# A change to a kernel

A Trainium2 kernel in Tile. Each change is traced through the code before it is run; then its result is given, and at the end why.

## The inputs

From the reference program:

~~~python
D_MODEL = 2048
BATCH = 1
SEQ = 512
DEPTH = 1
N_MIXERS = 4
HEAD_DIM = 64
N_HEADS = D_MODEL // HEAD_DIM
N_KV_HEADS = N_HEADS // 4
GQA_GROUP = N_HEADS // N_KV_HEADS
WINDOW = 128
Q_BLOCK = 128
DIFF_HEADS = D_MODEL // (2 * HEAD_DIM)
DIFF_V_DIM = 2 * HEAD_DIM
HGRN_HEAD_DIM = 128
HGRN_HEADS = D_MODEL // HGRN_HEAD_DIM
HGRN_CHUNK = 64
IDX_HEADS = 16
IDX_DIM = 64
TOPK_MAX = 256
D_FF = 5632
CONV_WIDTH = 3
NUM_BUCKETS = 32
MAX_DISTANCE = 128
RMS_EPS = 1e-6
N_SWA = len(range(0, DEPTH, N_MIXERS))
N_DIFF = len(range(1, DEPTH, N_MIXERS))
N_HGRN = len(range(2, DEPTH, N_MIXERS))
N_DSA = len(range(3, DEPTH, N_MIXERS))
SWA_SPLITS = (N_HEADS * HEAD_DIM, N_KV_HEADS * HEAD_DIM, N_KV_HEADS * HEAD_DIM)
SWA_IN = sum(SWA_SPLITS)
DIFF_SPLITS = (DIFF_HEADS * 2 * HEAD_DIM, DIFF_HEADS * 2 * HEAD_DIM, DIFF_HEADS * DIFF_V_DIM)
DIFF_IN = sum(DIFF_SPLITS)
HGRN_IN = 4 * HGRN_HEADS * HGRN_HEAD_DIM
DSA_IN = sum(DSA_SPLITS)
_drawn_inputs = setup_inputs
def setup_inputs(seed: int = 0) -> dict:
    key = jax.random.key(seed)
    ks = jax.random.split(key, 20)
    f32 = jnp.float32
    def dense(k, shape, fan_in):
        return jax.random.normal(k, shape, f32) * fan_in ** -0.5
    return {
        'x': jax.random.normal(ks[0], (BATCH, SEQ, D_MODEL), f32),
        'rel_bias_table': 0.3 * jax.random.normal(ks[1], (NUM_BUCKETS, N_HEADS), f32),
        'hgrn_lb_logits': 0.5 * jax.random.normal(ks[2], (DEPTH, HGRN_HEADS * HGRN_HEAD_DIM), f32),
        'norm_g': 1.0 + 0.02 * jax.random.normal(ks[3], (DEPTH, 4, D_MODEL), f32),
        'ffn_w_up': dense(ks[4], (DEPTH, D_MODEL, 2 * D_FF), D_MODEL),
        'ffn_conv': dense(ks[5], (DEPTH, CONV_WIDTH, 2 * D_FF), CONV_WIDTH),
        'ffn_w_down': dense(ks[6], (DEPTH, D_FF, D_MODEL), D_FF),
        'swa_w_in': dense(ks[7], (N_SWA, D_MODEL, SWA_IN), D_MODEL),
        'swa_w_out': dense(ks[8], (N_SWA, N_HEADS * HEAD_DIM, D_MODEL), N_HEADS * HEAD_DIM),
        'swa_sinks': 0.5 * jax.random.normal(ks[9], (N_SWA, N_HEADS), f32),
        'diff_w_in': dense(ks[10], (N_DIFF, D_MODEL, DIFF_IN), D_MODEL),
        'diff_w_out': dense(ks[11], (N_DIFF, DIFF_HEADS * DIFF_V_DIM, D_MODEL), DIFF_HEADS * DIFF_V_DIM),
        'diff_lambda': 0.1 * jax.random.normal(ks[12], (N_DIFF, 4, HEAD_DIM), f32),
        'diff_subln_g': 1.0 + 0.02 * jax.random.normal(ks[13], (N_DIFF, DIFF_V_DIM), f32),
        'hgrn_w_in': dense(ks[14], (N_HGRN, D_MODEL, HGRN_IN), D_MODEL),
        'hgrn_w_out': dense(ks[15], (N_HGRN, HGRN_HEADS * HGRN_HEAD_DIM, D_MODEL), HGRN_HEADS * HGRN_HEAD_DIM),
        'hgrn_norm_g': 1.0 + 0.02 * jax.random.normal(ks[16], (N_HGRN, HGRN_HEAD_DIM), f32),
        'dsa_w_in': dense(ks[17], (N_DSA, D_MODEL, DSA_IN), D_MODEL),
        'dsa_w_out': dense(ks[18], (N_DSA, N_HEADS * HEAD_DIM, D_MODEL), N_HEADS * HEAD_DIM),
    }
def setup_inputs(seed=0):
    import zlib
    import numpy as np
    out = dict(_drawn_inputs(seed))
    spreads = {}
    factors = {'swa_sinks': 4.139}
    for name, (base, spread) in spreads.items():
        noise = np.random.default_rng([zlib.crc32(name.encode()), seed]).standard_normal(out[name].shape)
        drawn = base * np.exp(spread * noise) if base else spread * noise
        out[name] = __import__('jax').numpy.asarray(drawn.astype(out[name].dtype))
    for name, factor in factors.items():
        out[name] = (out[name] * factor).astype(out[name].dtype)
    return out
~~~

## The kernel

This version passes the check below. Lines that stand in the diff are not repeated here, as marked.

~~~python
import math
from contextlib import ExitStack
import numpy as np
import concourse.bass as bass
import concourse.tile as tile
from concourse import mybir
from concourse._compat import with_exitstack
from concourse.masks import make_identity
F32 = mybir.dt.float32
F32R = mybir.dt.float32r
AF = mybir.ActivationFunctionType
ALU = mybir.AluOpType
PSUM = bass.MemoryType.PSUM
DRAM = bass.MemoryType.DRAM
P = 128
D = 2048
S = 512
NT = S // P
KT = D // P
DFF = 5632
NF = DFF // P
HD = 64
NH = 32
NKV = 8
WIN = 128
# ... lines 26 to 48 stand in the diff
        nc.scalar.activation(hi, src, AF.Copy)
        nc.vector.tensor_tensor(lo, src, hi.bitcast(F32), ALU.subtract)
    def weights(dram, u):
        raw = wraw.tile([P, 1024], F32, name="raw")
        nc.sync.dma_start(raw, dram[u])
        hi = wsp.tile([P, 1024], F32R, name="wh")
# ... lines 55 to 65 stand in the diff
        return tuple(t[:, k * 512:(k + 1) * 512] for t in w)
    def moving(kt, t0=0, t1=NT):
        return ah[:, t0:t1, kt, :], al[:, t0:t1, kt, :]
    def station(b, kt):
        return ah[:, b, kt, :], al[:, b, kt, :]
    def project(o, dram, u0):
        o3 = o.rearrange("p (a b) -> p a b", a=NT)
        for u in range(2):
            w = weights(dram, u0 + u)
# ... lines 75 to 80 stand in the diff
        nc.scalar.activation(v[:, 1:2], v[:, 0:1], AF.Sqrt)
        nc.vector.reciprocal(v[:, 2:3], v[:, 1:2])
        nc.vector.scalar_tensor_tensor(v[:, 3:4], v[:, 2:3], v[:, 0:1], v[:, 2:3], ALU.mult, ALU.mult)
        nc.vector.tensor_scalar(v[:, 3:4], v[:, 3:4], -0.5, 1.5, ALU.mult, ALU.add)
        nc.vector.tensor_tensor(r, v[:, 2:3], v[:, 3:4], ALU.mult)
    gc = const.tile([P, KT], F32, name="gc")
# ... lines 87 to 269 stand in the diff
    with ExitStack() as op:
        gp = op.enter_context(pool("gp", 1))
        xs = op.enter_context(pool("xs", 2))
        small = op.enter_context(pool("small2", 4))
        g1 = gp.tile([P, D], F32, name="g1")
        g2 = gp.tile([P, D], F32, name="g2")
        nc.scalar.dma_start(g1, grow[0:1, :].to_broadcast([P, D]))
        nc.scalar.dma_start(g2, grow[1:2, :].to_broadcast([P, D]))
        ss = gp.tile([P, NT, 4], F32, name="ssm")
        def evac_m(b, d, o):
            c = slice(d * 512, (d + 1) * 512)
            junk = xs.tile([P, 512], F32, name="junk")
            nc.scalar.activation(junk, o, AF.Square, accum_out=ss[:, b, d:d + 1])
            nc.vector.tensor_tensor(y[:, b, c], o, g1[:, c], ALU.mult)
        def finish_tok(b):
            s1 = small.tile([P, 4], F32, name="s1")
            nc.vector.tensor_reduce(s1[:, 0:1], ss[:, b, :], mybir.AxisListType.X, ALU.add)
            rstd(s1[:, 1:2], s1[:, 0:1], D, small)
            xt = xs.tile([P, D], F32, name="xt")
            nc.sync.dma_start(xt, x[b * P:(b + 1) * P, :])
            s2 = small.tile([P, 4], F32, name="s2")
            for h in range(2):
                c = slice(h * 1024, (h + 1) * 1024)
                nc.vector.scalar_tensor_tensor(y[:, b, c], y[:, b, c], s1[:, 1:2], xt[:, c], ALU.mult, ALU.add)
                nc.scalar.activation(xt[:, c], y[:, b, c], AF.Square, accum_out=s2[:, h:h + 1])
            nc.scalar.dma_start(x2d[b], y[:, b, :])
            nc.vector.tensor_tensor(s2[:, 2:3], s2[:, 0:1], s2[:, 1:2], ALU.add)
            rstd(s2[:, 3:4], s2[:, 2:3], D, small)
# ... lines 298 to 334 stand in the diff
        nc.scalar.activation(c, o, AF.Copy, scale=w[:, 2:3])
        nc.vector.scalar_tensor_tensor(c[:, 1:], o[:, :S - 1], w[:, 1:2], c[:, 1:], ALU.mult, ALU.add)
        nc.vector.scalar_tensor_tensor(c[:, 2:], o[:, :S - 2], w[:, 0:1], c[:, 2:], ALU.mult, ALU.add)
        return c
    def gate(f, o):
        cg = conv_half(o[0], f, 0)
        nc.scalar.activation(cg, cg, AF.Silu)
        cv = conv_half(o[1], f, 1)
        nc.vector.tensor_tensor(cv, cg, cv, ALU.mult)
        h = hp.tile([P, 2, S], F32R, name="h")
# ... lines 345 to 377 stand in the diff
            prod(o, lhs, wide(ws[k // 2], k % 2), k == 0, k == FC - 1)
        cs = slice(d * 512, (d + 1) * 512)
        if c == 0:
            nc.scalar.activation(y[:, b, cs], o, AF.Copy)
        else:
            nc.vector.tensor_tensor(y[:, b, cs], o, y[:, b, cs], ALU.add)
    def wd(c, d):
        return [weights(wdn, (c * ND + d) * 2 + u) for u in range(2)]
    def down(c):
        for d in range(ND):
            ws = wd(c, d)
# ... lines 389 to 395 stand in the diff
        up(FC * c)
        down(c - 1)
        for k in range(1, FC):
            up(FC * c + k)
    acts.close()
    fin = ctx.enter_context(pool("fin", 1))
    small = ctx.enter_context(pool("small3", 4))
    g3 = fin.tile([P, D], F32, name="g3")
    nc.scalar.dma_start(g3, grow[2:3, :].to_broadcast([P, D]))
    x2 = [fin.tile([P, D], F32, name=f"x2_{b}") for b in range(NT)]
    for b in range(NT):
        nc.sync.dma_start(x2[b], x2d[b])
    ws = [wd(NC - 1, d) for d in range(ND)]
    for b in range(NT):
        s1 = small.tile([P, 8], F32, name="s1")
        for d in range(ND):
            cs = slice(d * 512, (d + 1) * 512)
            down_group(NC - 1, b, d, ws[d])
            junk = fin.tile([P, 512], F32, name="junk", bufs=2)
            nc.scalar.activation(junk, y[:, b, cs], AF.Square, accum_out=s1[:, d:d + 1])
            nc.vector.tensor_tensor(y[:, b, cs], y[:, b, cs], g3[:, cs], ALU.mult)
        nc.vector.tensor_reduce(s1[:, 4:5], s1[:, 0:4], mybir.AxisListType.X, ALU.add)
        rstd(s1[:, 5:6], s1[:, 4:5], D, small)
        for h in range(2):
            c = slice(h * 1024, (h + 1) * 1024)
            nc.vector.scalar_tensor_tensor(x2[b][:, c], y[:, b, c], s1[:, 5:6], x2[b][:, c], ALU.mult, ALU.add)
# ... lines 422 to 428 stand in the diff
    large = np.minimum(exact + (ratio * (NBUCK - exact)).astype(np.int32), NBUCK - 1)
    bucket = np.where(n < exact, n, large)
    live = (dist >= 0) & (dist < WIN)
    onehot = ((bucket[None, :] == np.arange(NBUCK)[:, None]) & live[None, :]).astype(np.float32)
    masked = np.broadcast_to(np.where(live, 0.0, MASKED).astype(np.float32), (NH, BLEN))
    return onehot, np.ascontiguousarray(masked)
def _stationary(w):
    k, n = w.shape
    return np.ascontiguousarray(w.reshape(2, 8, P, n // P, P).transpose(3, 0, 2, 1, 4)).reshape(n // P * 2, P, 1024)
def _moving(w, group):
    k, n = w.shape
    t = w.reshape(k // (group * P), group // 2, 2, P, n // 512, 512).transpose(0, 4, 1, 3, 2, 5)
    return np.ascontiguousarray(t).reshape(-1, P, 1024)
def _layout(x, rel_bias_table, norm_g, ffn_w_up, ffn_conv, ffn_w_down, swa_w_in, swa_w_out, swa_sinks):
    x = x[0]
    win = swa_w_in[0]
    up = ffn_w_up[0].reshape(D, 2, NF, P).transpose(0, 2, 1, 3).reshape(D, 2 * DFF)
    wo = swa_w_out[0].reshape(4, 2, 4, HD, D).transpose(0, 2, 1, 3, 4).reshape(D, D)
    onehot, masked = _bucket_constants()
    return {
        "xT": np.ascontiguousarray(x.T.reshape(KT, P, S).transpose(1, 0, 2)).reshape(P, KT * S),
        "x": np.ascontiguousarray(x),
        "gcol": np.ascontiguousarray(norm_g[0, 0].reshape(KT, P).T),
        "grow": np.ascontiguousarray(norm_g[0, 1:4]),
# ... lines 453 to 462 stand in the diff
        "wdn": _moving(ffn_w_down[0], FC),
    }
def kernel(x, rel_bias_table, hgrn_lb_logits, norm_g, ffn_w_up, ffn_conv, ffn_w_down,
           swa_w_in, swa_w_out, swa_sinks, diff_w_in, diff_w_out, diff_lambda, diff_subln_g,
           hgrn_w_in, hgrn_w_out, hgrn_norm_g, dsa_w_in, dsa_w_out):
    import concourse.bacc as bacc
    from concourse.bass_utils import run_bass_kernel_spmd
    arrays = _layout(*(np.asarray(a) for a in (x, rel_bias_table, norm_g, ffn_w_up, ffn_conv, ffn_w_down,
                                                swa_w_in, swa_w_out, swa_sinks)))
    nc = bacc.Bacc("TRN2", target_bir_lowering=False, num_devices=1, dynamic_dma_scratch_size=1024)
    args = [nc.dram_tensor(f"in_{n}", a.shape, mybir.dt.from_np(a.dtype), kind="ExternalInput").ap()
            for n, a in arrays.items()]
    args.append(nc.dram_tensor("out_0", (S, D), F32, kind="ExternalOutput").ap())
    with tile.TileContext(nc) as tc:
        trunk(tc, *args)
    r = run_bass_kernel_spmd(nc, [{f"in_{n}": a for n, a in arrays.items()}], core_ids=[0])
    return r.results[0]["out_0"].reshape(1, S, D)
~~~

## The check

Each version is built for the chip and then run in the instruction-level simulator with its race detector on. The run must end, and the outputs must be finite and agree with the reference within bounds. A version can fail by a data race, a semaphore race, a deadlock, NaN or inf, wrong values, a read of memory that it has not written, or a refusal by the build. The simulator fills memory that was never written with NaN and refuses most reads of bytes that still belong to an earlier tile. Tile gives a tile its slot at its first write; tiles of one tag take their slots in the order in which the code first writes them, while other ready work may be reordered; a deadlock over slots is found when the kernel is built.

## Change 1, to the kernel above

~~~diff
--- before.py
+++ after.py
@@ -26,23 +26,25 @@
 NBUCK = 32
 EPS = 1e-6
 MASKED = -1.0e30
-BLEN = 384
+QH = P // 2
+WK = P + QH
+BLEN = 2 * P
 FC = 4
 ND = D // 512
 @with_exitstack
 def trunk(ctx, tc, xT, x, gcol, grow, table, onehot, masked, sinks, conv,
-          wk, wv, wq, wo, wup, wdn, out):
+          wkv, wq, wo, wup, wdn, out):
     nc = tc.nc
     pool = lambda name, bufs, **kw: tc.tile_pool(name=name, bufs=bufs, **kw)
     const = ctx.enter_context(pool("const", 1))
-    wraw = ctx.enter_context(pool("wraw", 3))
+    wraw = ctx.enter_context(pool("wraw", 2))
     wsp = ctx.enter_context(pool("wsp", 8))
     ps = ctx.enter_context(pool("ps", 1, space=PSUM))
     dr = ctx.enter_context(pool("dr", 1, space=DRAM))
     acts = ctx.enter_context(ExitStack())
     act = acts.enter_context(pool("act", 1))
-    def bank(tag):
-        return ps.tile([P, 512], F32, tag=tag, name=tag, bufs={"mm": 4, "sc": 2, "tp": 1, "pv": 1}[tag])
+    def bank(i):
+        return ps.tile([P, 512], F32, name=f"b{i}", bufs=1)
     ah = act.tile([P, NT, KT, P], F32R, name="ah")
     al = act.tile([P, NT, KT, P], F32R, name="al")
     def split(hi, lo, src):
@@ -55,11 +57,15 @@
         lo = wsp.tile([P, 1024], F32R, name="wl")
         split(hi, lo, raw)
         return hi, lo
+    def mm(o, l, r, start, stop):
+        tc.keep_in_program_order(nc.tensor.matmul(o, l, r, start=start, stop=stop))
+    def flip(o, src):
+        tc.keep_in_program_order(nc.tensor.transpose(o, src, ident))
     def prod(o, lhs, rhs, start, stop):
         (lh, ll), (rh, rl) = lhs, rhs
-        nc.tensor.matmul(o, lh, rh, start=start, stop=False)
-        nc.tensor.matmul(o, lh, rl, start=False, stop=False)
-        nc.tensor.matmul(o, ll, rh, start=False, stop=stop)
+        mm(o, lh, rh, start, False)
+        mm(o, lh, rl, False, False)
+        mm(o, ll, rh, False, stop)
     def cols(w, k):
         return tuple(t[:, k * P:(k + 1) * P] for t in w)
     def wide(w, k):
@@ -75,6 +81,7 @@
             for k in range(8):
                 kt = u * 8 + k
                 prod(o3, cols(w, k), moving(kt), kt == 0, kt == KT - 1)
+                yield
     def rstd(r, ss, n, work):
         v = work.tile([P, 4], F32, name="rs")
         nc.vector.tensor_scalar(v[:, 0:1], ss, 1.0 / n, EPS, ALU.mult, ALU.add)
@@ -87,183 +94,249 @@
     nc.scalar.dma_start(gc, gcol)
     ident = const.tile([P, P], F32, name="ident")
     make_identity(nc, ident)
-    sink = const.tile([P, NH], F32, name="sink")
+    sink = const.tile([P, NKV, 2], F32, name="sink")
     cw = const.tile([P, 2 * NF, 3], F32, name="cw")
-    od = dr.tile([4, P, NT, 512], F32, name="od")
+    od = dr.tile([3, 2, P, NT, 512], F32, name="od")
     ed = dr.tile([NH, BLEN], F32, name="ed")
+    rd = dr.tile([NT, P], F32, name="rd")
     with ExitStack() as att:
         one = att.enter_context(pool("one", 1))
-        kvp = att.enter_context(pool("kvp", 3))
-        sp = att.enter_context(pool("sp", 3))
-        two = att.enter_context(pool("two", 2))
-        small = att.enter_context(pool("small", 4))
-        for c in range(8):
-            r = wraw.tile([P, 1024], F32, name="raw")
-            nc.sync.dma_start(r, xT[:, c * 1024:(c + 1) * 1024])
-            for h in range(2):
-                kt = 2 * c + h
-                src = r[:, h * 512:(h + 1) * 512].rearrange("p (a b) -> p a b", a=NT)
+        rc = one.tile([P, NT], F32, name="rc")
+        rb = one.tile([P, S], F32, name="rb")
+        vs = one.tile([P, NT, NKV, P], F32R, name="vs")
+        kn = one.tile([P, 4, S], F32, name="kn")
+        pts = [one.tile([P, 2, 2, 2 * P], F32, name=f"pt{i}") for i in range(2)]
+        with ExitStack() as ph:
+            pa = ph.enter_context(pool("pa", 3))
+            def token_half(b, h, ss):
+                r = pa.tile([P, 1024], F32, name="xr")
+                nc.sync.dma_start(r, x[b * P:(b + 1) * P, h * 1024:(h + 1) * 1024])
+                nc.scalar.activation(r, r, AF.Square, accum_out=ss[:, h:h + 1])
+                if h == 1:
+                    nc.vector.tensor_tensor(ss[:, 0:1], ss[:, 0:1], ss[:, 1:2], ALU.add)
+                    rstd(rc[:, b:b + 1], ss[:, 0:1], D, pa)
+            def x_slice(kt, src):
+                src = src.rearrange("p (a b) -> p a b", a=NT)
                 nc.scalar.activation(ah[:, :, kt, :], src, AF.Copy, scale=gc[:, kt:kt + 1])
                 nc.vector.scalar_tensor_tensor(al[:, :, kt, :], src, gc[:, kt:kt + 1],
                                                ah[:, :, kt, :].bitcast(F32), ALU.mult, ALU.subtract)
-        rc = one.tile([P, NT], F32, name="rc")
-        rb = one.tile([P, S], F32, name="rb")
-        rq = one.tile([P, S], F32, name="rq")
-        def token_scales():
-            for b in range(NT):
-                ss = small.tile([P, 2], F32, name="ss")
-                for h in range(2):
-                    r = wraw.tile([P, 1024], F32, name="raw")
-                    nc.sync.dma_start(r, x[b * P:(b + 1) * P, h * 1024:(h + 1) * 1024])
-                    nc.scalar.activation(r, r, AF.Square, accum_out=ss[:, h:h + 1])
-                nc.vector.tensor_tensor(ss[:, 0:1], ss[:, 0:1], ss[:, 1:2], ALU.add)
-                rstd(rc[:, b:b + 1], ss[:, 0:1], D, small)
-            pb = bank("tp")
-            for b in range(NT):
-                nc.tensor.transpose(pb[:, b * P:(b + 1) * P], rc[:, b:b + 1].to_broadcast([P, P]), ident)
-            nc.scalar.activation(rb, pb, AF.Copy)
-            nc.vector.tensor_scalar_mul(rq, pb, HD ** -0.5)
-        def bias_rows():
-            r = wraw.tile([P, 1024], F32, name="raw")
+            r = pa.tile([P, 1024], F32, name="xr")
             oh, mk, tb = r[:NBUCK, :BLEN], r[:NH, BLEN:2 * BLEN], r[:NBUCK, 2 * BLEN:2 * BLEN + NH]
             nc.scalar.dma_start(tb, table)
             nc.scalar.dma_start(oh, onehot)
             nc.scalar.dma_start(mk, masked)
-            nc.scalar.dma_start(sink, sinks.to_broadcast([P, NH]))
-            nc.scalar.dma_start(cw, conv)
-            pe = bank("pv")
-            nc.tensor.matmul(pe[:NH, :BLEN], tb, oh, start=True, stop=True)
+            pe = bank(7)
+            mm(pe[:NH, :BLEN], tb, oh, True, True)
             nc.vector.tensor_tensor(mk, pe[:NH, :BLEN], mk, ALU.add)
             nc.scalar.dma_start(ed, mk)
-        vs = one.tile([P, NT, NKV, P], F32R, name="vs")
+            pkv = [bank(i) for i in range(8)]
+            ss = None
+            for kt in range(KT):
+                if kt == 0:
+                    for h in range(2):
+                        r = pa.tile([P, 512], F32, name="xs")
+                        nc.sync.dma_start(r, xT[:, h * 512:(h + 1) * 512])
+                        if h == 0:
+                            w = weights(wkv, 0)
+                        x_slice(h, r)
+                elif kt % 2 == 0:
+                    r = pa.tile([P, 1024], F32, name="xr")
+                    nc.sync.dma_start(r, xT[:, kt * 512:(kt + 2) * 512])
+                    for h in range(2):
+                        x_slice(kt + h, r[:, h * 512:(h + 1) * 512])
+                if kt:
+                    w = weights(wkv, kt)
+                if kt == 1:
+                    for e in range(2):
+                        nc.scalar.dma_start(sink[e * HD:(e + 1) * HD],
+                                            sinks[e:e + 1].to_broadcast([HD, 2 * NKV]).rearrange("p (j g) -> p j g", g=2))
+                    nc.scalar.dma_start(cw, conv)
+                if 4 <= kt < 12:
+                    if kt % 2 == 0:
+                        ss = pa.tile([P, 2], F32, name="ss")
+                    token_half((kt - 4) // 2, kt % 2, ss)
+                if kt == 12:
+                    nc.scalar.dma_start(rd.rearrange("b p -> p b"), rc)
+                    nc.scalar.dma_start(rb, rd.rearrange("b p -> (b p)")[None, :].to_broadcast([P, S]))
+                for i in range(4):
+                    o3 = pkv[i].rearrange("p (a b) -> p a b", a=NT)
+                    prod(o3, cols(w, i), moving(kt), kt == 0, kt == KT - 1)
+                for b in range(NT):
+                    prod(pkv[4 + b], station(b, kt), wide(w, 1), kt == 0, kt == KT - 1)
+            for i in range(4):
+                nc.vector.tensor_tensor(kn[:, i, :], pkv[i], rb, ALU.mult)
+        kvp = att.enter_context(pool("kvp", 2))
+        sp = att.enter_context(pool("sp", 3))
+        two = att.enter_context(pool("two", 2))
+        small = att.enter_context(pool("small", 4))
+        nc.gpsimd.memset(pts[0], 0.0)
+        nc.gpsimd.memset(pts[1], 0.0)
+        for b in range(NT):
+            vn = two.tile([P, 512], F32, name="qn")
+            nc.vector.tensor_scalar_mul(vn, pkv[4 + b], rc[:, b:b + 1])
+            v4 = vn.rearrange("p (j e d) -> p j e d", e=2, d=HD)
+            t4 = vs[:, b].rearrange("p (j e) (s d) -> p j e s d", e=2, s=2)
+            for e in range(2):
+                nc.scalar.activation(t4[:, :, e, e, :], v4[:, :, e, :], AF.Copy)
+                nc.vector.tensor_tensor(t4[:, :, e, 1 - e, :], v4[:, :, e, :],
+                                        t4[:, :, e, e, :].bitcast(F32), ALU.subtract)
         xk = {}
-        def proj_k(i):
-            pk = bank("mm")
-            project(pk, wk, 2 * i)
-            return pk
-        def evac_k(i, pk):
-            kn = two.tile([P, S], F32, name="qn")
-            nc.vector.tensor_tensor(kn, pk, rb, ALU.mult)
+        bias = {}
+        def keys(j):
+            i, e = divmod(j, 2)
+            a, b = slice(e * HD, (e + 1) * HD), slice((1 - e) * HD, (2 - e) * HD)
+            t = kvp.tile([P, 2, S], F32R, name="xk")
+            src = kn[a, i, :]
+            nc.scalar.activation(t[a, e, :], src, AF.Copy)
+            nc.scalar.activation(t[b, 1 - e, :], src, AF.Copy)
+            hi = t[a, e, :].bitcast(F32)
+            nc.vector.tensor_tensor(t[b, e, :], src, hi, ALU.subtract)
+            nc.vector.tensor_tensor(t[a, 1 - e, :], src, hi, ALU.subtract)
+            xk[j] = t
+            bias[j] = two.tile([P, 2, WK], F32, name="bias")
+            for e in range(2):
+                nc.scalar.dma_start(bias[j][e * HD:(e + 1) * HD],
+                                    bass.AP(tensor=ed.tensor, offset=ed.offset + (4 * j + e) * BLEN,
+                                            ap=[[1, HD], [2 * BLEN, 2], [1, WK]]))
+        sq = {}
+        def proj_q(t):
+            pq = bank(t % 2)
+            yield from project(pq, wq, 2 * t)
+            qn = two.tile([P, S], F32, name="qn")
+            nc.vector.scalar_tensor_tensor(qn, pq, HD ** -0.5, rb, ALU.mult, ALU.mult)
+            s2 = sp.tile([P, 2 * NT, 2, QH], F32R, name="sq")
             for e in range(2):
                 a, b = slice(e * HD, (e + 1) * HD), slice((1 - e) * HD, (2 - e) * HD)
-                t = kvp.tile([P, 2, S], F32R, name="xk")
-                nc.scalar.activation(t[a, e, :], kn[a], AF.Copy)
-                nc.scalar.activation(t[b, 1 - e, :], kn[a], AF.Copy)
-                hi = t[a, e, :].bitcast(F32)
-                nc.vector.tensor_tensor(t[b, e, :], kn[a], hi, ALU.subtract)
-                nc.vector.tensor_tensor(t[a, 1 - e, :], kn[a], hi, ALU.subtract)
-                xk[2 * i + e] = t
-        def proj_v():
-            pv = [bank("mm") for _ in range(2)] + [bank("sc") for _ in range(2)]
-            for u in range(8):
-                w = weights(wv, u)
-                for k in range(2):
-                    kt = 2 * u + k
-                    for b in range(NT):
-                        prod(pv[b], station(b, kt), wide(w, k), kt == 0, kt == KT - 1)
-            return pv
-        def evac_v(pv):
-            for b in range(NT):
-                vn = two.tile([P, 512], F32, name="qn")
-                nc.vector.tensor_scalar_mul(vn, pv[b], rc[:, b:b + 1])
-                v4 = vn.rearrange("p (j e d) -> p j e d", e=2, d=HD)
-                t4 = vs[:, b].rearrange("p (j e) (s d) -> p j e s d", e=2, s=2)
-                for e in range(2):
-                    nc.scalar.activation(t4[:, :, e, e, :], v4[:, :, e, :], AF.Copy)
-                    nc.vector.tensor_tensor(t4[:, :, e, 1 - e, :], v4[:, :, e, :],
-                                            t4[:, :, e, e, :].bitcast(F32), ALU.subtract)
-        sq = {}
-        def proj_q(t):
-            pq = bank("mm")
-            project(pq, wq, 2 * t)
-            qn = two.tile([P, S], F32, name="qn")
-            nc.vector.tensor_tensor(qn, pq, rq, ALU.mult)
-            s2 = sp.tile([P, 2, S], F32R, name="sq")
-            for e in range(2):
-                a, b = slice(e * HD, (e + 1) * HD), slice((1 - e) * HD, (2 - e) * HD)
-                nc.scalar.activation(s2[a, e, :], qn[a], AF.Copy)
-                nc.vector.tensor_tensor(s2[b, e, :], qn[a], s2[a, e, :].bitcast(F32), ALU.subtract)
+                src = qn[a].rearrange("p (b q) -> p b q", q=QH)
+                nc.scalar.activation(s2[a, :, e, :], src, AF.Copy)
+                nc.vector.tensor_tensor(s2[b, :, e, :], src, s2[a, :, e, :].bitcast(F32), ALU.subtract)
             sq[t] = s2
         o32 = {}
-        def attend(j):
-            i, e = divmod(j, 2)
-            bias = two.tile([P, 4, 2 * P], F32, name="bias")
-            nc.sync.dma_start(bias, bass.AP(tensor=ed.tensor, offset=ed.offset + 4 * j * BLEN,
-                                            ap=[[1, P], [BLEN, 4], [1, 2 * P]]))
-            for n in range(NT):
-                k0 = P if n == 0 else 0
-                nk = 2 * P - k0
-                pt = two.tile([P, 4, 2 * P], F32, name="pt")
-                st = small.tile([P, 4, 4], F32, name="st")
-                for g2 in range(2):
-                    pc = bank("sc").rearrange("p (a b) -> p a b", a=2)
-                    for g in range(2):
-                        h = 2 * g2 + g
-                        q = sq[2 * j + g2][:, g, n * P:(n + 1) * P]
-                        for v in range(2):
-                            key = xk[j][:, v, n * P - P + k0:(n + 1) * P]
-                            nc.tensor.matmul(pc[:, g, k0:], q, key, start=v == 0, stop=v == 1)
-                        nc.vector.tensor_tensor_reduce(pt[:, h, k0:], pc[:, g, k0:], bias[:, h, :nk][:, ::-1], 1.0,
-                                                       sink[:, 4 * j + h:4 * j + h + 1], ALU.add, ALU.max,
-                                                       st[:, 0, h:h + 1])
+        class Unit:
+            def __init__(self, u):
+                self.u = u
+                self.j, self.n = divmod(u, NT)
+                self.pt = pts[u % 2]
+                self.th = {}
+            def span(self, s):
+                if self.n:
+                    return QH * s, WK
+                return P, QH * (s + 1)
+            def scores(self, s):
+                j, n = self.j, self.n
+                if s == 0:
+                    if n == 0:
+                        keys(j)
+                    self.st = small.tile([P, 4, 4], F32, name="st")
+                st, pt = self.st, self.pt
+                k0, nk = self.span(s)
+                pc = bank(2 + (2 * self.u + s) % 3).rearrange("p (g k) -> p g k", g=2)
+                for g in range(2):
+                    m = 2 * s + g
+                    q = sq[2 * j + g][:, 2 * n + s].rearrange("p e q -> p (e q)")
+                    for v in range(2):
+                        key = xk[j][:, v, (n - 1) * P + k0:(n - 1) * P + k0 + nk]
+                        mm(pc[:, g, :nk], q, key, v == 0, v == 1)
+                    nc.vector.tensor_tensor_reduce(pt[:, s, g, k0:k0 + nk], pc[:, g, :nk],
+                                                   bias[j][:, g, :nk][:, ::-1], 1.0,
+                                                   sink[:, j, g:g + 1], ALU.add, ALU.max, st[:, 0, m:m + 1])
+                if s == 0:
+                    return
                 nc.vector.tensor_scalar_mul(st[:, 1, :], st[:, 0, :], -1.0)
-                for h in range(4):
-                    nc.scalar.activation(pt[:, h, k0:], pt[:, h, k0:], AF.Exp, bias=st[:, 1, h:h + 1],
-                                         accum_out=st[:, 2, h:h + 1])
-                nc.vector.tensor_tensor(st[:, 3, :], sink[:, 4 * j:4 * j + 4], st[:, 0, :], ALU.subtract)
+                for m in range(4):
+                    k0, nk = self.span(m // 2)
+                    p = pt[:, m // 2, m % 2, k0:k0 + nk]
+                    nc.scalar.activation(p, p, AF.Exp, bias=st[:, 1, m:m + 1], accum_out=st[:, 2, m:m + 1])
+                d3 = st[:, 3, :].rearrange("p (s g) -> p s g", s=2)
+                nc.vector.tensor_tensor(d3, sink[:, j, None, :].to_broadcast([P, 2, 2]),
+                                        st[:, 0, :].rearrange("p (s g) -> p s g", s=2), ALU.subtract)
                 nc.scalar.activation(st[:, 3, :], st[:, 3, :], AF.Exp)
                 nc.vector.tensor_tensor(st[:, 2, :], st[:, 2, :], st[:, 3, :], ALU.add)
                 nc.vector.reciprocal(st[:, 2, :], st[:, 2, :])
-                for h in range(4):
-                    nc.vector.tensor_scalar_mul(pt[:, h, k0:], pt[:, h, k0:], st[:, 2, h:h + 1])
-                po = bank("pv")
-                for c in range(k0 // P, 2):
-                    pp = bank("tp")
-                    for h in range(4):
-                        nc.tensor.transpose(pp[:, h * P:(h + 1) * P], pt[:, h, c * P:(c + 1) * P], ident)
-                    th = two.tile([P, 512], F32R, name="th")
-                    tl = two.tile([P, 512], F32R, name="tl")
-                    split(th, tl, pp)
-                    v = vs[:, n - 1 + c, j, :]
-                    nc.tensor.matmul(po, v, th, start=c == k0 // P, stop=False)
-                    nc.tensor.matmul(po, v, tl, start=False, stop=c == 1)
+                for m in range(4):
+                    k0, nk = self.span(m // 2)
+                    p = pt[:, m // 2, m % 2, k0:k0 + nk]
+                    nc.vector.tensor_scalar_mul(p, p, st[:, 2, m:m + 1])
+            def turn(self, c):
+                if c == 0 and self.n == 0:
+                    return
+                pp = bank(5 + c)
+                for m in range(4):
+                    flip(pp[:, m * P:(m + 1) * P], self.pt[:, m // 2, m % 2, c * P:(c + 1) * P])
+                th = two.tile([P, 512], F32R, name="th")
+                tl = two.tile([P, 512], F32R, name="tl")
+                split(th, tl, pp)
+                self.th[c] = th, tl
+            def values(self, c):
+                j, n = self.j, self.n
+                if c == 0 and n == 0:
+                    return
+                if c == 0 or n == 0:
+                    self.po = bank(7)
+                v = vs[:, n - 1 + c, j, :]
+                for k in range(2):
+                    mm(self.po, v, self.th[c][k], k == 0 and (c == 0 or n == 0), c == 1 and k == 1)
+                if c == 0:
+                    return
+                i, e = divmod(j, 2)
                 if e == 0:
                     o32[n] = two.tile([P, 512], F32, name="o32", bufs=4)
+                o, po = o32[n], self.po
                 a, b = slice(e * HD, (e + 1) * HD), slice((1 - e) * HD, (2 - e) * HD)
-                nc.scalar.activation(o32[n][a], po[b], AF.Copy)
-                nc.vector.tensor_tensor(o32[n][a], po[a], o32[n][a], ALU.add)
-                if e == 1:
-                    if i < 3:
-                        nc.scalar.dma_start(od[i, :, n, :], o32[n])
-                    else:
-                        dst = slice(4 * i, 4 * i + 4)
-                        split(ah[:, n, dst, :].rearrange("p a b -> p (a b)"),
-                              al[:, n, dst, :].rearrange("p a b -> p (a b)"), o32[n])
-        pk = proj_k(0)
-        bias_rows()
-        token_scales()
-        pv = proj_v()
-        evac_k(0, pk)
-        evac_v(pv)
-        for i in range(4):
-            for t in range(4):
-                proj_q(4 * i + t)
-                if t == 1:
-                    attend(2 * i)
-            if i < 3:
-                pk = proj_k(i + 1)
-            attend(2 * i + 1)
-            if i < 3:
-                evac_k(i + 1, pk)
-        for i in range(3):
-            for h in range(2):
-                r = wraw.tile([P, 1024], F32, name="raw")
-                nc.sync.dma_start(r.rearrange("p (n c) -> p n c", n=2), od[i, :, 2 * h:2 * h + 2, :])
-                dst = (slice(None), slice(2 * h, 2 * h + 2), slice(4 * i, 4 * i + 4))
-                src = r.rearrange("p (n g q) -> p n g q", n=2, g=4)
-                for n in range(2):
-                    d = (slice(None), 2 * h + n, slice(4 * i, 4 * i + 4))
-                    split(ah[d], al[d], src[:, n])
+                nc.scalar.activation(o[a], po[b], AF.Copy)
+                nc.vector.tensor_tensor(o[a], po[a], o[a], ALU.add)
+                if e == 0:
+                    return
+                if i == 3:
+                    hi, lo = ah[:, n, 12:16, :], al[:, n, 12:16, :]
+                else:
+                    hi = two.tile([P, 4, P], F32R, name="oh", bufs=1)
+                    lo = two.tile([P, 4, P], F32R, name="ol", bufs=1)
+                src = o.rearrange("p (s g q) -> p s g q", s=2, q=QH)
+                split(hi.rearrange("p g (s q) -> p s g q", s=2), lo.rearrange("p g (s q) -> p s g q", s=2), src)
+                if i < 3:
+                    for v, t in enumerate((hi, lo)):
+                        nc.sync.dma_start(od[i, v, :, n, :], t.bitcast(F32).rearrange("p g q -> p (g q)"))
+        def reload(i):
+            for v, t in enumerate((ah, al)):
+                nc.sync.dma_start(t[:, :, 4 * i:4 * i + 4, :].bitcast(F32),
+                                  od[i, v].rearrange("p n (g q) -> p n g q", g=4))
+        d0 = {}
+        uo = {}
+        def first_out():
+            for i in range(3):
+                reload(i)
+            for toks, bs in (((0, 1), (0, 1)), ((2, 3), (3, 4))):
+                for b, k in zip(toks, bs):
+                    d0[b] = bank(k)
+                for u in range(6):
+                    if u not in uo:
+                        uo[u] = weights(wo, u)
+                    for b in toks:
+                        for k in range(2):
+                            prod(d0[b], station(b, 2 * u + k), wide(uo[u], k), u + k == 0, False)
+                            yield
+        def fillers():
+            for t in range(2, 16):
+                yield from proj_q(t)
+            yield from first_out()
+        events = {}
+        for u in range(NKV * NT):
+            t = Unit(u)
+            for off, f, a in ((0, t.scores, 0), (1, t.scores, 1), (12, t.turn, 0), (13, t.turn, 1),
+                              (15, t.values, 0), (16, t.values, 1)):
+                events.setdefault(8 * u + off, []).append((f, a))
+        for t in range(2):
+            for _ in proj_q(t):
+                pass
+        at = 0
+        for _ in fillers():
+            for f, a in events.pop(at, ()):
+                f(a)
+            at += 1
+        for k in sorted(events):
+            for f, a in events[k]:
+                f(a)
     x2d = dr.tile([NT, P, D], F32, name="x2d")
     acc = ctx.enter_context(pool("acc", 1, side="right"))
     y = acc.tile([P, NT, D], F32, name="y")
@@ -298,37 +371,52 @@
             for h in range(4):
                 c = slice(h * 512, (h + 1) * 512)
                 nc.vector.scalar_tensor_tensor(xt[:, c], y[:, b, c], s2[:, 3:4], g2[:, c], ALU.mult, ALU.mult)
-                pp = bank("sc")
+            return xt
+        def turn_tok(b, xt):
+            for h in range(4):
+                pp = bank(3 + h % 2)
                 for k in range(4):
-                    nc.tensor.transpose(pp[:, k * P:(k + 1) * P], xt[:, (4 * h + k) * P:(4 * h + k + 1) * P], ident)
+                    flip(pp[:, k * P:(k + 1) * P], xt[:, (4 * h + k) * P:(4 * h + k + 1) * P])
                 d = (slice(None), b, slice(4 * h, 4 * h + 4))
                 split(ah[d].rearrange("p a b -> p (a b)"), al[d].rearrange("p a b -> p (a b)"), pp)
-        def oproj(d, toks, tags):
-            o = {b: bank(t) for b, t in zip(toks, tags)}
-            for u in range(8):
+        def oproj(d, o, us):
+            for u in us:
                 w = weights(wo, 8 * d + u)
-                for b in toks:
+                for b in range(NT):
                     for k in range(2):
                         kt = 2 * u + k
                         prod(o[b], station(b, kt), wide(w, k), kt == 0, kt == KT - 1)
-            for b in toks:
+            for b in range(NT):
                 evac_m(b, d, o[b])
-        oproj(0, range(4), ["mm"] * 4)
-        oproj(1, range(4), ["sc", "sc", "tp", "pv"])
-        oproj(2, range(4), ["mm"] * 4)
-        oproj(3, (0, 1), ["tp", "pv"])
-        finish_tok(0)
-        finish_tok(1)
-        oproj(3, (2, 3), ["tp", "pv"])
-        finish_tok(2)
-        finish_tok(3)
+        oproj(0, d0, (6, 7))
+        oproj(1, [bank(k) for k in (2, 5, 6, 7)], range(8))
+        oproj(2, [bank(k) for k in (0, 1, 3, 4)], range(8))
+        ws = [weights(wo, 24 + u) for u in range(8)]
+        xn = {}
+        for b, bk in enumerate((2, 5, 6, 7)):
+            o = bank(bk)
+            for kt in range(KT):
+                prod(o, station(b, kt), wide(ws[kt // 2], kt % 2), kt == 0, kt == KT - 1)
+                if kt == 12 and b > 1:
+                    turn_tok(b - 2, xn[b - 2])
+            evac_m(b, 3, o)
+            xn[b] = finish_tok(b)
+        wu = {(h, u): weights(wup, 2 * h + u) for h in range(4) for u in range(2)}
+        o = [bank(k) for k in (0, 1, 2, 5)]
+        def up_part(t0, hs):
+            for h in hs:
+                o3 = o[h].rearrange("p (a b) -> p a b", a=NT)[:, t0:t0 + 2, :]
+                for kt in range(KT):
+                    prod(o3, cols(wu[h, kt // 8], kt % 8), moving(kt, t0, t0 + 2), kt == 0, kt == KT - 1)
+        up_part(0, (0, 1))
+        turn_tok(2, xn[2])
+        up_part(0, (2, 3))
+        turn_tok(3, xn[3])
+        up_part(2, range(4))
     ffs = ctx.enter_context(ExitStack())
     hp = ffs.enter_context(pool("hp", 6, side="right"))
     cp = ffs.enter_context(pool("cp", 2, side="right"))
     hs = {}
-    def up_mm(f, halves=False):
-        o = [bank("mm") for _ in range(2)]
-        return o
     def conv_half(o, f, half):
         c = cp.tile([P, S], F32, name=f"c{half}")
         w = cw[:, half * NF + f, :]
@@ -345,33 +433,15 @@
         split(h[:, 0, :], h[:, 1, :], cv)
         hs[f] = h
     def up(f):
-        o = [bank("mm") for _ in range(2)]
+        o = [bank(k) for k in ((0, 1), (2, 5))[f % 2]]
         for half in range(2):
-            project(o[half], wup, 4 * f + 2 * half)
+            for _ in project(o[half], wup, 4 * f + 2 * half):
+                pass
         gate(f, o)
-    def up_first(fs):
-        os = {}
-        ws = {}
-        for f in fs:
-            for half in range(2):
-                os[f, half] = bank("mm")
-                for u in range(2):
-                    ws[f, half, u] = weights(wup, 4 * f + 2 * half + u)
-        for t0 in (0, 2):
-            for f in fs:
-                for half in range(2):
-                    o3 = os[f, half].rearrange("p (a b) -> p a b", a=NT)[:, t0:t0 + 2, :]
-                    for kt in range(KT):
-                        prod(o3, cols(ws[f, half, kt // 8], kt % 8), moving(kt, t0, t0 + 2), kt == 0, kt == KT - 1)
-        for f in fs:
-            gate(f, [os[f, 0], os[f, 1]])
-    dtags = ["sc", "tp", "sc", "pv"]
     cnt = [0]
-    def dbank():
+    def down_group(c, b, d, ws):
+        o = bank((3, 4, 6, 7)[cnt[0] % 4])
         cnt[0] += 1
-        return bank(dtags[cnt[0] % 4])
-    def down_group(c, b, d, ws):
-        o = dbank()
         for k in range(FC):
             h = hs[FC * c + k]
             lhs = tuple(h[:, v, b * P:(b + 1) * P] for v in range(2))
@@ -389,7 +459,8 @@
             for b in range(NT):
                 down_group(c, b, d, ws)
     NC = NF // FC
-    up_first((0, 1))
+    gate(0, o[0:2])
+    gate(1, o[2:4])
     up(2)
     up(3)
     for c in range(1, NC):
@@ -422,7 +493,7 @@
             nc.sync.dma_start(out[b * P:(b + 1) * P, c], x2[b][:, c])
 def _bucket_constants():
     m = np.arange(BLEN)
-    dist = m - (P - 1)
+    dist = m - (QH - 1)
     n = np.maximum(dist, 0)
     exact = NBUCK // 2
     ratio = np.log(np.maximum(n, 1).astype(np.float32) / exact) / math.log(128 / exact)
@@ -453,10 +524,9 @@
         "table": np.ascontiguousarray(rel_bias_table),
         "onehot": onehot,
         "masked": masked,
-        "sinks": np.ascontiguousarray(swa_sinks[0].reshape(1, NH)),
+        "sinks": np.ascontiguousarray(swa_sinks[0].reshape(NH // 2, 2).T),
         "conv": np.ascontiguousarray(ffn_conv[0].reshape(3, 2 * NF, P).transpose(2, 1, 0)),
-        "wk": _stationary(win[:, D:D + 512]),
-        "wv": _moving(win[:, D + 512:], KT),
+        "wkv": np.ascontiguousarray(win[:, D:].reshape(KT, P, 1024)),
         "wq": _stationary(win[:, :D]),
         "wo": _moving(wo, KT),
         "wup": _stationary(up),
~~~

### Trace

1. Hunks, in order.
- Constants: QH=64, WK=192, BLEN=256; `wraw` 3→2; `bank(i)` gives tags b0..b7, one slot each.
- `mm`, `flip` keep PE in program order; `project` becomes a generator.
- Phase 1: bias rows in b7, K into b0-3, V into b4-7 from `wkv`; `rd`, `rb`, `kn`, `pts`.
- Attention: `keys`, `proj_q` (b0/b1), `Unit` (scores b2-4, turn b5/b6, values b7), `od`, `reload`, `first_out` (b0,b1,b3,b4), event schedule.
- Out projection: `turn_tok`, `oproj`, `ws`, `wu`, `up_part`.
- FFN: fixed banks; `gate(0..1)`.
- Host: `dist` offset, `sinks`, `wkv`.

2. Phase 1. `pe` in b7 is read by the add into `mk` before `pkv[7]` is first written. `kn` and `vn` read `pkv` after kt=15. `token_half` at kt 4..11 covers (b,h) = (0,0)..(3,1); `rd` and `rb` are written at kt=12, after all of `rc`. kt=0 slices 0,1; kt=14 slices 14,15. All of `ah` is written.

3. Schedule. `fillers` yields 14×16=224 times for q tiles 2..15, then 2×6×2×2=48: at = 0..271. Tile t yields at 16(t−2)..16(t−2)+15; its evacuation is traced just before the next yield. Head j starts at 32j and needs `sq[2j+1]`, traced before event 32j. For j=7: tile 15 ends at 223, event 224 follows. Last event is 248+16=264, inside the range.

4. `sq` slots (3). Tile t+3 reuses t's slot. Tile 3 is written before event 32; tile 0 is last read at 25. Tile 4 before 48; tile 1 last read at 25. Tile 5 before 64; tile 2 last read at 57. No cycle. `xk`, `bias` (2): head j+2 at 32j+64, long after 32j+25.

5. `pts`. Unit u+2 scores at 8u+16, 8u+17; turns of u at 8u+12, 8u+13 come earlier. Are stale values read in the unwritten columns? For n>0, s=0 writes 0:192, s=1 writes 64:256. For n=0, s=0 writes 128:192, s=1 128:256, and only c=1 (128:256) is turned. Columns 192:256 of s=0 and 0:64 of s=1 are never written after the memsets, so they stay 0.

6. `th`/`tl` (2 slots): turns at 8u+12, 13, values at 15, 16, next turns at 8u+20. `po` in b7: values(1) of u at 8u+16, values(0) of u+1 at 8u+23. `o32` has 4 slots for n=0..3, released at e=1. Closed.

7. PSUM in `first_out`. Score bank is 2+(2u+s)%3. u=28 (224, 225): 56%3=2→b4, 57→b2. u=29 (232, 233): b3, b4. u=30 (240, 241): b2, b3. u=31 (248, 249): 62%3=2→b4, 63→b2. `d0[0]`, `d0[1]` in b0, b1 run at 224..247, with no conflict. `d0[2]` in b3 is first written in the yield at=248, after the last b3 score at 241. `d0[3]=bank(4)` is created before event 248, but is first written two yields later (at=250). The score tile of event 248 is written first and read by its `tensor_tensor_reduce`; the slot goes at first write, so `d0[3]` follows it. No score uses b3/b4 after 249.

8. `reload` overwrites `ah[:, :, 0:12]` before event 224, after the last q matmul. `od[2]` comes from j=5, last unit 23, values(1) at 200. Written. `ah[:, n, 12:16]` is written for j=7 at 240..264; `first_out` reads only kt 0..11, and `oproj(0, d0, (6, 7))` reads 12..15 afterwards with stop at kt=15. `uo` holds 6 of 8 `wsp` slots.

9. Legality of `reload`: the DMA writes a float32 view of a float32r tile that a matmul then reads. The Trainium skill, DMA page, says a float32r destination casts; the view is float32 on both sides, so no cast. Whether the build demands a rounding producer the Trainium skill does not say; left open.

10. Bias. Partition p in half e is head 4j+e+2g: `q` is `sq[2j+g]`, free order (e,q), head 2(2j+g)+e. Offset `(4*j+e)*BLEN`, step `2*BLEN`: agrees. `bias[q,k]=ed[q+k]`, reversed: q+nk−1−k', max 63+191=254<256. dist = q+nk−64−k'. For n>0: query nP+64s+q, key (n−1)P+64s+k', dist 128+q−k'; formula 192−64=128. For n=0: query 64s+q, key k'; nk−64=64s. Both match. The window reaches dist 127 at k'=q+1. Covered.

11. Sinks. `reshape(16,2).T[e]` index 2j+g = head 4j+2g+e. Matches. `st` index m=2s+g matches `d3` broadcast over s.

12. Score halves. `s2[a,:,e]` = hi, `s2[b,:,e]` = lo. For q e=0: rows 0:64 hi, 64:128 lo; e=1 reversed. Key v: for key parity e, `t[a,e]`=hi, `t[b,e]`=lo, `t[b,1-e]`=hi, `t[a,1-e]`=lo. Summing both v gives every q row times hi and lo. Full product. In `keys`, the two SBUF inputs `src` and `hi` both start at a.

13. Output order. `pp` columns are (m=(s,g), e, q) = (s, head 2g+e, q). `src` is "(s g q)" with g=4, written to "g (s q)". Partition half is j parity; kt=4i+g matches `wo`'s transpose (i, g, e, d). V hi sits at half e, lo at 1−e, and the two halves are added into `o[a]`: one PSUM input each.

14. `wsp` slots in the out projection. `ws` holds all 8 until b=3's matmuls; the `wu` writes wait on them, and those matmuls precede in PE order. `wraw` loads on the sync queue wait on splits that depend only on earlier work. `xt` has 2 slots: `finish_tok(2)` follows `turn_tok(0)` (b=2, kt=12); `finish_tok(3)` follows `turn_tok(1)`. `turn_tok` uses b3/b4, free after `oproj(2)` evacuation. The output `o` banks 0,1,2,5 avoid them.

15. `up_part`. Tokens 0:2 then 2:4 in one bank; each group finishes before the next starts, and the Trainium skill, PSUM page, says a start clears bits, not data. `up_part(2)` follows `turn_tok(2)`, `turn_tok(3)`. `wup` index 2h+u = 4f+2·half+u for h=2f+half. `up(2)` takes b0,b1 after `gate(0)`; down uses 3,4,6,7.

16. Space per partition in attention, KiB: `ah`,`al` 64; `wsp` 64; `wraw` 8; const about 1.7 (cw 1056 B, ident 512); `one` rb 2, vs 16, kn 8, pts 8 =34; `kvp` 8; `sp` 12; `two` qn 4, bias 3, th 4, tl 4, o32 8, oh 2, ol 2 =27; small about 0.4. Sum 219.1. In bytes: 217 KiB=222208, const 64+512+64+1056=1696, rc 32, small 256+; about 224200. Limit 229376−1024=228352. It fits by about 4 KiB. Phase 1 replaces 47 KiB by `pa` 18.

17. Weighing. No slot cycle, stale read or index fault was found. The riskiest access is `d0[3]` in b4 against the score at event 248, closed by its first write at yield 250. Open: the float32 DMA into `ah`/`al`, and the tight space. The forecast is a pass.

Verdict before the run: it passes the check (chance of passing: 70 in 100).

### Result

The version passed the check.

## Why change 1 passed

A near version was refused by the build:

~~~text
AssertionError: matmul: the stationary operand (lhsT) lowers to [[1024, 128], [512, 2], [1, 64]], which must be a [K, M] pattern with exactly one free dimension (got 3 dims including the partition dim); slice or rearrange lhsT so its free dims merge (the compiler back end: "RHS AP can only have one free dimension")
  line 542, in kernel: trunk(tc, *args)
  line 330, in trunk: f(a)
  line 234, in scores: mm(pc[:, g, :nk], q, key, v == 0, v == 1)
  line 61, in mm: tc.keep_in_program_order(nc.tensor.matmul(o, l, r, start=start, stop=stop))
~~~

From that version to this one (the hunks that bear on the fault; 2 others are left out):

~~~diff
--- before.py
+++ after.py
@@ -201,9 +205,10 @@
             qn = two.tile([P, S], F32, name="qn")
             nc.vector.scalar_tensor_tensor(qn, pq, HD ** -0.5, rb, ALU.mult, ALU.mult)
-            s2 = sp.tile([P, 2, S], F32R, name="sq")
+            s2 = sp.tile([P, 2 * NT, 2, QH], F32R, name="sq")
             for e in range(2):
                 a, b = slice(e * HD, (e + 1) * HD), slice((1 - e) * HD, (2 - e) * HD)
-                nc.scalar.activation(s2[a, e, :], qn[a], AF.Copy)
-                nc.vector.tensor_tensor(s2[b, e, :], qn[a], s2[a, e, :].bitcast(F32), ALU.subtract)
+                src = qn[a].rearrange("p (b q) -> p b q", q=QH)
+                nc.scalar.activation(s2[a, :, e, :], src, AF.Copy)
+                nc.vector.tensor_tensor(s2[b, :, e, :], src, s2[a, :, e, :].bitcast(F32), ALU.subtract)
             sq[t] = s2
         o32 = {}
@@ -229,5 +234,5 @@
                 for g in range(2):
                     m = 2 * s + g
-                    q = sq[2 * j + g][:, :, n * P + s * QH:n * P + (s + 1) * QH]
+                    q = sq[2 * j + g][:, 2 * n + s].rearrange("p e q -> p (e q)")
                     for v in range(2):
                         key = xk[j][:, v, (n - 1) * P + k0:(n - 1) * P + k0 + nk]
~~~

The near version broke at the stationary operand of the score matmul. The change stacks two heads of 64 queries into 128 columns, so `q` spans both `e` and a 64-query block.

The near version kept `sq` as `[P, 2, S]` and sliced `[:, :, n * P + s * QH:n * P + (s + 1) * QH]`. A row holds 1024 elements, `e` steps 512 and the run is 64. That is the message's `[[1024, 128], [512, 2], [1, 64]]`, raised at `mm(pc[:, g, :nk], q, key, ...)`.

The deciding rule comes from the message: lhsT must have exactly one free dimension.

This version allocates `[P, 2 * NT, 2, QH]` and reads `[:, 2 * n + s].rearrange("p e q -> p (e q)")`. There `e` steps 64 over runs of 64, which merge into one run of 128. The writes follow that layout through `src = qn[a].rearrange("p (b q) -> p b q", q=QH)`.

The kernel before the change used `[P, 2, S]` safely, because `[:, g, n * P:(n + 1) * P]` fixed one head. `moving(kt)` has two free dimensions but is the moving operand. On a chip: not run.

The trace in hindsight. The forecast rested on steps 3 to 8, the slot and bank schedule, whose counts recompute: 224 + 48 yields, last event 264, `d0[3]` first written at 250. No step checked the operand that the near version's refusal names. Step 10 notes "free order (e,q)" only to number heads, and step 12 checks values, not that lhsT merges to one free dimension. Step 16 lists `small` at about 0.4 KiB, but its four `st` slots of 64 bytes make 0.25 KiB. Its total recounts to 224192 bytes; its limit 228352 was a guess from `dynamic_dma_scratch_size=1024`. The result settles both doubts of step 17 for the build and the simulator: the float32 DMA in `reload` is accepted, and the space fits. The chip was not run.

To carry over. When a change packs two blocks, such as two heads, into one stationary matmul operand, work out the steps of the slice. With a contiguous inner run, as here, and without `perf_mode=DoubleRow`, the outer step must equal the inner run so that the free dimensions merge into one, or this build refuses the matmul.
